# A change to a kernel

A Trainium2 kernel in raw Bass. Each change is traced through the code before it is run; then its result is given, and at the end why.

## The inputs

From the reference program:

~~~python
D_MODEL = 1024
BATCH = 1
SEQ = 512
DEPTH = 1
HEAD_DIM = 64
DSA_HEADS = 8
DSA_Q_RANK = 256
DSA_KV_RANK = 128
IDX_HEADS = 4
IDX_DIM = 64
DSA_TOPK_MAX = 256
MOBA_HEADS = 8
MOBA_BLOCK = 256
MOBA_TOPK = 3
D_FF = 2816
N_MOD = 9
DSA_Q_CHUNK = 128
MOBA_Q_CHUNK = 16
EPS = 1e-6
DSA_WIDTH = DSA_HEADS * HEAD_DIM
MOBA_WIDTH = MOBA_HEADS * HEAD_DIM
IN_SPLITS = (DSA_Q_RANK, DSA_KV_RANK, IDX_DIM, IDX_HEADS, MOBA_WIDTH, MOBA_WIDTH, MOBA_WIDTH, D_MODEL, D_MODEL)
IN_WIDTH = DSA_Q_RANK + DSA_KV_RANK + IDX_DIM + IDX_HEADS + 3 * MOBA_WIDTH + 2 * D_MODEL
kernel_name = "hybrid_dsa_moba_macaron_adaln"
_drawn_inputs = setup_inputs
def setup_inputs(seed: int = 0) -> dict:
    key = jax.random.key(seed)
    ks = jax.random.split(key, 32)
    def nrm(k, shape, scale):
        return jax.random.normal(k, shape, jnp.float32) * scale
    def gain(k, shape):
        return 1.0 + 0.02 * jax.random.normal(k, shape, jnp.float32)
    L = DEPTH
    return {
        "x": nrm(ks[0], (BATCH, SEQ, D_MODEL), 1.0),
        "c": nrm(ks[1], (BATCH, D_MODEL), 1.0),
        "w_ada": nrm(ks[2], (L, D_MODEL, N_MOD * D_MODEL), 0.1 * D_MODEL ** -0.5),
        "b_ada": nrm(ks[3], (L, N_MOD * D_MODEL), 0.01),
        "g_ffn1": gain(ks[4], (L, D_MODEL)),
        "w1_ffn1": nrm(ks[5], (L, D_MODEL, D_FF), D_MODEL ** -0.5),
        "w3_ffn1": nrm(ks[6], (L, D_MODEL, D_FF), D_MODEL ** -0.5),
        "w2_ffn1": nrm(ks[7], (L, D_FF, D_MODEL), D_FF ** -0.5),
        "g_mix": gain(ks[8], (L, D_MODEL)),
        "w_in": nrm(ks[9], (L, D_MODEL, IN_WIDTH), D_MODEL ** -0.5),
        "g_cq": gain(ks[10], (L, DSA_Q_RANK)),
        "g_ckv": gain(ks[11], (L, DSA_KV_RANK)),
        "g_kidx": gain(ks[12], (L, IDX_DIM)),
        "b_kidx": nrm(ks[13], (L, IDX_DIM), 0.01),
        "w_uq": nrm(ks[14], (L, DSA_Q_RANK, DSA_HEADS, HEAD_DIM), DSA_Q_RANK ** -0.5),
        "w_qidx": nrm(ks[15], (L, DSA_Q_RANK, IDX_HEADS, IDX_DIM), DSA_Q_RANK ** -0.5),
        "w_uk": nrm(ks[16], (L, DSA_KV_RANK, DSA_HEADS, HEAD_DIM), DSA_KV_RANK ** -0.5),
        "w_uv": nrm(ks[17], (L, DSA_KV_RANK, DSA_HEADS, HEAD_DIM), DSA_KV_RANK ** -0.5),
        "w_proj_dsa": nrm(ks[18], (L, DSA_WIDTH, D_MODEL), DSA_WIDTH ** -0.5),
        "w_proj_moba": nrm(ks[19], (L, MOBA_WIDTH, D_MODEL), MOBA_WIDTH ** -0.5),
        "w_out": nrm(ks[20], (L, D_MODEL, D_MODEL), D_MODEL ** -0.5),
        "g_ffn2": gain(ks[21], (L, D_MODEL)),
        "w1_ffn2": nrm(ks[22], (L, D_MODEL, D_FF), D_MODEL ** -0.5),
        "w3_ffn2": nrm(ks[23], (L, D_MODEL, D_FF), D_MODEL ** -0.5),
        "w2_ffn2": nrm(ks[24], (L, D_FF, D_MODEL), D_FF ** -0.5),
        "g_final": gain(ks[25], (D_MODEL,)),
    }
def setup_inputs(seed=0):
    import zlib
    import numpy as np
    out = dict(_drawn_inputs(seed))
    spreads = {}
    factors = {'g_ffn1': 2.668, 'g_ckv': 8.0, 'b_kidx': 2.989, 'g_ffn2': 7.078, 'g_final': 2.799}
    for name, (base, spread) in spreads.items():
        noise = np.random.default_rng([zlib.crc32(name.encode()), seed]).standard_normal(out[name].shape)
        drawn = base * np.exp(spread * noise) if base else spread * noise
        out[name] = __import__('jax').numpy.asarray(drawn.astype(out[name].dtype))
    for name, factor in factors.items():
        out[name] = (out[name] * factor).astype(out[name].dtype)
    return out
~~~

## The kernel

This version passes the check below. Parts that the changes do not touch are left out, as marked.

~~~python
from contextlib import ExitStack
import concourse.bass as bass
from concourse import mybir
F32 = mybir.dt.float32
F32R = mybir.dt.float32r
ALU = mybir.AluOpType
ACT = mybir.ActivationFunctionType
AX = mybir.AxisListType
P = 128
SEQ = 512
D_MODEL = 1024
D_FF = 2816
HEADS = 8
HEAD_DIM = 64
IDX_HEADS = 4
TOPK = 128
EPS = 1e-6
KD = D_MODEL // P
KF = D_FF // P
KH = KF // 2
QT = SEQ // P
HP = HEADS // 2
# ... lines 23 to 40 left out
def build_layer(nc, x_in, c_in, w_ada, b_ada, g_ffn1, w1_ffn1, w3_ffn1, w2_ffn1, g_mix, w_in, g_cq, g_ckv,
# ... lines 42 to 44 left out
    with ctx:
        base = -(-nc.sbuf_base // 64) * 64
        def at(name, shape, offset, dt=F32):
            return nc.alloc_sbuf_tensor_at(name, [P] + shape, dt, offset=base + offset)
        raw = [at(f"raw{r}", [KH * P], r * 5632) for r in range(RAW)]
        raw2 = [at(f"raw2_{b}", [KH * 2 * P], b * 2 * 5632) for b in range(2)]
        w_hi = [at(f"w_hi{r}", [KH * P], 22528 + r * 5632, F32R) for r in range(SPL)]
        w_lo = [at(f"w_lo{r}", [KH * P], 33792 + r * 5632, F32R) for r in range(SPL)]
        xT = at("xT", [KD, SEQ], 45056)
        h_hi = at("h_hi", [KD, SEQ], 61440, F32R)
        h_lo = at("h_lo", [KD, SEQ], 77824, F32R)
        big = 94208
        g_hi = at("g_hi", [KF, SEQ], big, F32R)
        g_lo = at("g_lo", [KF, SEQ], big + 45056, F32R)
        tmp = at("tmp", [4, SEQ], big + 90112)
        nrm = at("nrm", [4, SEQ], big + 81920)
        ada = at("ada", [2, KD, 2 * P], big + 98304)
        ada0 = at("ada0", [ADA_GROUPS, KD, 4 * P], big)
        x_tok = at("x_tok", [QT, D_MODEL], big + 98304)
        x_sq = at("x_sq", [QT, D_MODEL], 77824)
        mod_row = at("mod_row", [2, SEQ], big + 65536)
        dq = at("dq", [HP, SEQ], big)
        dk = at("dk", [HP, SEQ], big + 8192)
        dv = at("dv", [QT, SEQ], big + 16384)
        qi = at("qi", [2, SEQ], big + 24576)
        ki = at("ki", [SEQ], big + 28672)
        score = at("score", [3, SEQ], big + 30720)
        dist = at("dist", [SEQ], big + 36864)
        mq = at("mq", [HP, SEQ], big + 38912)
        mk = at("mk", [HP, SEQ], big + 47104)
        mv = at("mv", [QT, SEQ], big + 55296)
# ... lines 76 to 82 stand in the diff
        gate = [at(f"gate{g}", [SEQ], big + (75776 + 2048 * g if g < KD else 38912 + 2048 * (g - KD))) for g in range(2 * KD)]
        o_hi = [at(f"o_hi{p}", [SEQ], big + (92160 + 2048 * p if p < HP else 55296 + 2048 * (p - HP)), F32R)
                for p in range(2 * HP)]
        o_lo = [at(f"o_lo{p}", [SEQ], big + (100352 + 2048 * p if p < HP else (24576, 26624, 28672, 108544)[p - HP]), F32R)
                for p in range(2 * HP)]
        cq = at("cq", [2, SEQ], big + 75776)
        ckv = at("ckv", [SEQ], big + 79872)
        kiw = at("kiw", [SEQ], big + 81920)
        s_uq = at("s_uq", [2, SEQ], big + 83968)
        s_qidx = at("s_qidx", [2, 256], big + 88064)
        s_uk = at("s_uk", [SEQ], big + 90112)
        s_uv = at("s_uv", [SEQ], big + 92160)
        lat_r = at("lat_r", [2, SEQ], big + 108544)
        kn = at("kn", [QT, P], big + 112640)
        mrg = at("mrg", [2, 3, SEQ], big)
        out_tok = at("out_tok", [QT, D_MODEL], big + 98304)
        fin = at("fin", [2, SEQ], 61440)
        msc = big + 114688
        ident = at("ident", [P], msc)
        ones = at("ones", [P], msc + 512)
        cols = at("cols", [P], msc + 1024)
        rows = at("rows", [P], big + 81920)
        ada_acc = at("ada_acc", [2, P], msc + 1536)
        mods = at("mods", [N_MOD * KD], msc + 2560)
        c_act = at("c_act", [KD], msc + 2880)
        a_mul = at("a_mul", [3, KD], msc + 2944)
        o_mul = at("o_mul", [3, KD], msc + 3072)
        stats = at("stats", [QT, 6], msc + 3200)
        mean = at("mean", [QT, 2], msc + 3328)
        k_rstd = at("k_rstd", [QT, 2], msc + 3392)
        widx = at("widx", [QT, IDX_HEADS], msc + 3456)
        nmax = at("nmax", [4, 1], msc + 3520)
        psumq = at("psumq", [4, 1], msc + 3552)
        rsum = at("rsum", [4, 1], msc + 3584)
# ... lines 117 to 121 left out
        ps = ctx.enter_context(nc.psum_tensor("ps", [P, 8, SEQ], F32))
        B_SUM, B_MOD = 4, 5
# ... lines 124 to 133 left out
        unit_done = sem("unit_done")
# ... lines 135 to 167 left out
        evac = sem("evac")
# ... lines 169 to 181 left out
        vt_psum = sem("vt_psum")
        vt_done = sem("vt_done")
# ... lines 184 to 186 left out
        s_psum = sem("s_psum")
        s_used = sem("s_used")
        m_done = sem("m_done")
        e_done = sem("e_done")
        r_done = sem("r_done")
        p_done = sem("p_done")
        pt_psum = sem("pt_psum")
        pt_done = sem("pt_done")
        pv_done = sem("pv_done")
# ... lines 196 to 248 left out
        def split_hi(act, f, u4, j, nk):
# ... lines 250 to 256 left out
            nc.scalar.activation(tiles_of(w_hi[j % SPL], nk), raw_of(f, j, nk), ACT.Copy).then_inc(hi_done, 1)
# ... lines 258 to 275 left out
        def unit(bank, j, rhs_hi, rhs_lo, nk=KD, k0=0, start=True, stop=True):
            for kk in range(nk):
                last = mm3(bank, j, kk, rhs_hi[:, k0 + kk, :], rhs_lo[:, k0 + kk, :],
                           start and kk == 0, stop and kk == nk - 1)
            return last
# ... lines 281 to 285 left out
        def dve_square_sum(dve, n, k):
# ... lines 287 to 291 left out
            nc.vector.tensor_tensor(tmp[:, 2, :], tmp[:, 2 if k > 1 else 0, :], tmp[:, k % 2, :], ALU.add)\
                .then_inc(acc_done, 1)
        def pe_keep_busy(count):
            for _ in range(count):
                nc.tensor.matmul(ps[:, 7, 0:P], ident[:, :], ones[:, :], start=True, stop=True)
        def pe_token_sums(pe, n):
            pe.wait_ge(acc_done, 6 * n)
            pe.wait_ge(sq_done, KD * n)
            for t in range(QT):
                nc.tensor.matmul(ps[:, B_SUM, t:t + 1], tmp[:, 2, t * P:(t + 1) * P], ones[:, 0:1], start=True, stop=False)
                last = nc.tensor.matmul(ps[:, B_SUM, t:t + 1], tmp[:, (KD - 1) % 2, t * P:(t + 1) * P], ones[:, 0:1],
                                        start=False, stop=True)
            last.then_inc(sum_done, 1)
# ... lines 305 to 316 left out
        def act_sqrt(act, n):
# ... lines 318 to 321 left out
            nc.scalar.activation(rtok[:, :], ps[:, B_SUM, 0:QT] if n else tsum[:, :], ACT.Sqrt, bias=eps[:, :], scale=1.0 / D_MODEL)\
                .then_inc(sqrt_done, 1)
        def dve_diag(dve, dst, r, done_sem, count):
            nc.vector.reciprocal(r, r).then_inc(rstd_done, 1)
            dve.wait_ge(rstd_done, count)
            nc.vector.tensor_tensor(dst.rearrange("p (t n) -> p t n", t=QT), ident[:, :].unsqueeze(1).broadcast_to([P, QT, P]),
                                    r.unsqueeze(2).broadcast_to([P, QT, P]), ALU.mult).then_inc(done_sem, 1)
# ... lines 329 to 332 left out
        def dve_scaled(n, k):
            nc.vector.scalar_tensor_tensor(nrm[:, k % 4, :], ps[:, B_SUM, :], a_mul[:, n, k:k + 1], xT[:, k, :],
                                           ALU.mult, ALU.mult).then_inc(u_done, 1)
        def dve_low(dve, n, k):
            dve.wait_ge(hhi_done, KD * n + k + 1)
            nc.vector.scalar_tensor_tensor(h_lo[:, k, :], nrm[:, k % 4, :], mods[:, 24 * n + k:24 * n + k + 1],
                                           h_hi[:, k, :].bitcast(F32), ALU.add, ALU.subtract).then_inc(hlo_done, 1)
# ... lines 340 to 346 left out
        def act_h(act, n):
            act_sqrt(act, n)
            for k in range(KD):
                act.wait_ge(u_done, KD * n + k + 1)
                nc.scalar.activation(h_hi[:, k, :], nrm[:, k % 4, :], ACT.Identity,
                                     bias=mods[:, 24 * n + k:24 * n + k + 1]).then_inc(hhi_done, 1)
# ... lines 353 to 369 left out
        def pe_first_pair(pe, u, ready, at_, bank=0):
            lag = 4
            pe.wait_ge(lo_done, split(u))
            for kk in range(KD + lag):
                for q, k in ((0, kk), (1, kk - lag)):
# ... lines 375 to 378 left out
                    if 0 <= k < KD:
                        last = mm3(bank + q, u + q, k, h_hi[:, k, :], h_lo[:, k, :], k == 0, k == KD - 1)
                        if k == KD - 1:
                            last.then_inc(unit_done, 1)
# ... lines 383 to 423 left out
        def pe_token_major(pe, d, slot):
            pe.wait_ge(fin_done, d + 1)
            pe.wait_ge(g_done, 2 * KF + 2)
            for t in range(QT):
                last = nc.tensor.transpose(ps[:, 2 + slot, t * P:(t + 1) * P], fin[:, slot, t * P:(t + 1) * P], ident[:, :])
            last.then_inc(fin_psum, 1)
        def act_pair(act, f, i, jp, nk):
            u = U_UP[f] + 4 * i + 2 * jp
            pair = KF * f + 2 * i + jp
            act.wait_ge(unit_done, u + 1 + SPL)
            act.wait_ge(g_done, pair + 1)
# ... lines 435 to 437 left out
            act.wait_ge(g_done, pair + 1 + 2)
            nc.scalar.activation(g_hi[:, bass.ds(2 * i + jp, 1), :], tmp[:, 2 + jp:3 + jp, :],
                                 ACT.Copy).then_inc(ghi_done, 1)
# ... lines 441 to 446 left out
        def dve_pair(dve, f, i, jp, nk):
            pair = KF * f + 2 * i + jp
            for q in (2, 3):
                split_lo(dve, f, U_UP[f] // 4 + i + (jp == 1), (2 * jp + q) % 4, nk)
            dve.wait_ge(silu_done, pair + 1)
            dve.wait_ge(unit_done, U_UP[f] + 4 * i + 2 * jp + 2 + SPL)
            nc.vector.tensor_tensor(tmp[:, 2 + jp, :], tmp[:, jp, :], ps[:, 2 * jp + 1, :],
                                    ALU.mult).then_inc(g_done, 1)
            dve.wait_ge(ghi_done, pair + 1)
# ... lines 456 to 474 left out
        def act_final(act, d):
            if d >= 2:
                act.wait_ge(fin_psum, d - 1)
            nc.scalar.activation(fin[:, d % 2, :], xT[:, d, :], ACT.Copy, scale=cols[:, R_GF + d:R_GF + d + 1])\
# ... lines 479 to 481 left out
        def act_token_major(act, d):
            act.wait_ge(fin_psum, d + 1)
            nc.scalar.activation(out_tok[:, :, d * P:(d + 1) * P], ps[:, 2 + d % 2, :].rearrange("p (t n) -> p t n", t=QT),
                                 ACT.Copy).then_inc(fin_tok, 1)
        def residual(dve, n, d, bank):
            nc.vector.scalar_tensor_tensor(xT[:, d, :], ps[:, bank, :], o_mul[:, n, d:d + 1], xT[:, d, :],
                                           ALU.mult, ALU.add).then_inc(x_done, 1)
        def dve_down(dve, f):
            if f == 0:
                dve_gate(dve)
            for d in range(KD):
                lo_u(dve, U_DOWN[f] + 2 * d + 2)
                dve_square_sum(dve, 1 + 2 * f, d - 1)
                dve.wait_ge(unit_done, done(U_DOWN[f] + 2 * d + 1))
                residual(dve, 2 * f, d, d % 2)
                lo_u(dve, U_DOWN[f] + 2 * d + 3)
        def dve_gate(dve):
            dve.wait_ge(ada_used, 2 + 2 * KF)
            nc.vector.tensor_tensor(mods[:, 16:24], ps[:, B_MOD, 16:24], cols[:, 16:24], ALU.add).then_inc(mod_done, 1)
            dve.wait_ge(mod_done, 1)
            nc.vector.tensor_scalar(o_mul[:, 0, :], mods[:, 16:24], 0.5, 0.5, ALU.mult, ALU.add).then_inc(mod_done, 1)
            dve.wait_ge(mod_done, 2)
        def dve_mods(dve):
            dve.wait_ge(ada_used, 2 + N_MOD * KD - ADA_FIRST)
            nc.vector.tensor_tensor(mods[:, 24:72], ps[:, B_MOD, 24:72], cols[:, 24:72], ALU.add).then_inc(mod_done, 1)
            dve.wait_ge(mod_done, 3)
            nc.vector.tensor_scalar(o_mul[:, 1, :], mods[:, 40:48], 1.0, None, ALU.add).then_inc(mod_done, 1)
            nc.vector.tensor_scalar(o_mul[:, 2, :], mods[:, 64:72], 0.5, 0.5, ALU.mult, ALU.add).then_inc(mod_done, 1)
            for n, r in ((1, R_GM), (2, R_G2)):
# ... lines 511 to 529 stand in the diff
            return 3 * (r // 2) + 2 * (r % 2)
        block = ctx.enter_context(nc.Block())
        @block.sync
        def _(sp):
            load_rows(sp, ((R_C, c_in), (R_BADA, b_ada), (R_G1, g_ffn1), (R_GM, g_mix), (R_G2, g_ffn2)))
            for t in range(QT):
                sp.dma_start(x_tok[:, t, :], x_in[0, t * P:(t + 1) * P, :]).then_inc(x_in_done[t], 16)
            def ada_group(r):
                c = (r // 2) * 4 * P + (D_MODEL if r % 2 == 0 else 0)
                for half in range(2):
                    k = half * KD // 2
                    sp.dma_start(ada0[:, r, k:k + KD // 2, :], w_ada_v[:, k:k + KD // 2, c:c + 4 * P])\
                        .then_inc(ada0_in[r][half], 16)
            ada_group(0)
            ada_group(1)
            ada_group(2)
            ada_group(3)
            load_first(sp, 0)
            load_first(sp, 1)
            load_first(sp, 2)
            load_first(sp, 3)
            sp_ffn(sp, 0, 1)
            for q in range(4):
                load_cols(sp, U_LAT + q, q, w_in_v, q * P, 0, KD)
            for q in range(4):
                load_cols(sp, U_QKV + q, q, w_in_v, QKV_COL + q * P, 0, KD)
            sp.wait_ge(unit_done, done(U_LAT - 1))
            sp.dma_start(s_uq[:], w_uq[0].rearrange("(k p) h d -> p k (h d)", p=P)).then_inc(small_in, 16)
            sp.dma_start(s_qidx[:], w_qidx[0].rearrange("(k p) h d -> p k (h d)", p=P)).then_inc(small_in, 16)
# ... lines 559 to 573 left out
        def _(pe):
# ... lines 575 to 578 left out
            nc.tensor.transpose(ps[:, B_MOD, 0:N_ROWS], rows[0:N_ROWS, :], ident[0:N_ROWS, 0:N_ROWS]).then_inc(cols_psum, 1)
            for t in range(QT):
                pe.wait_ge(x_in_done[t], 16)
            for k in range(KD):
# ... lines 583 to 585 left out
                for t in range(QT):
                    last = nc.tensor.transpose(ps[:, bank, t * P:(t + 1) * P], x_tok[:, t, k * P:(k + 1) * P], ident[:, :])
                last.then_inc(xt_psum, 1)
            def group_row(r, first, last):
# ... lines 590 to 593 left out
                for k in range(first, last):
                    nc.tensor.matmul(ps[0:1, 6 + r % 2, :], c_act[:, k:k + 1], ada0[:, r, k, :], start=k == KD // 2, stop=False)
            def group_columns(r):
# ... lines 597 to 603 left out
                for q in range(4):
                    n = mod0_col(r) + q
                    last = nc.tensor.matmul(ps[:, B_MOD, n:n + 1], mod_row[0:1, r % 2, q * P:(q + 1) * P], ones[0:1, 0:1],
                                            start=True, stop=True)
                last.then_inc(ada0_sum, 1)
# ... lines 609 to 618 left out
            def single(u):
                pe.wait_ge(lo_done, split(u))
                if u >= U_LAT + 4:
                    pe.wait_ge(evac, u - U_LAT - 3)
                for kk in range(KD):
                    last = mm3(u % 4, u, kk, h_hi[:, kk, :], h_lo[:, kk, :], kk == 0, kk == KD - 1)
                last.then_inc(unit_done, 1)
# ... lines 626 to 631 left out
            for t in range(QT):
                for r in range(2):
                    nc.tensor.matmul(ps[:, 4, t:t + 1], lat_sq[:, r, t * P:(t + 1) * P], ones[:, 0:1], start=r == 0, stop=r == 1)
                last = nc.tensor.matmul(ps[:, 4, QT + t:QT + t + 1], lat_sq[:, 2, t * P:(t + 1) * P], ones[:, 0:1],
                                        start=True, stop=True)
            last.then_inc(lat_psum, 1)
            pe.wait_ge(evac, 4)
            for t in range(QT):
                last = nc.tensor.transpose(ps[:, 7, t * 68:(t + 1) * 68], kiw[0:68, t * P:(t + 1) * P], ident[0:68, 0:68])
            last.then_inc(lat_psum, 1)
# ... lines 642 to 649 left out
            for t in range(QT):
                last = nc.tensor.transpose(ps[:, 7, t * P:(t + 1) * P], kn[:, t, :], ident[:, :])
            last.then_inc(kn_psum, 1)
            pe.wait_ge(small_in, 64)
            pe.wait_ge(lat_dve, 14)
            for n in range(14):
# ... lines 656 to 658 left out
                if n < 6:
                    for r in range(2):
                        w = s_qidx[:, r, n * P:(n + 1) * P] if n < 2 else s_uq[:, r, (n - 2) * P:(n - 1) * P]
                        last = nc.tensor.matmul(ps[:, bank, :], w, cq[:, r, :], start=r == 0, stop=r == 1)
                elif n < 10:
                    last = nc.tensor.matmul(ps[:, bank, :], s_uk[:, (n - 6) * P:(n - 5) * P], ckv[:, :], start=True, stop=True)
                else:
                    last = nc.tensor.matmul(ps[:, bank, :], ckv[:, (n - 10) * P:(n - 9) * P], s_uv[:, :], start=True, stop=True)
                last.then_inc(prj_psum, 1)
            single(U_QKV + 6)
            pe.wait_ge(prj_free, 14)
            pe.wait_ge(lat_dve, 15)
            n = 0
            for c in range(1, QT):
                for h in range(IDX_HEADS):
                    if n >= 3:
                        pe.wait_ge(is_relu, n - 2)
                    o = 64 * (h % 2)
                    nc.tensor.matmul(ps[:, 4 + n % 3, 0:(c + 1) * P], qi[o:o + 64, h // 2, c * P:(c + 1) * P],
                                     ki[o:o + 64, 0:(c + 1) * P], start=True, stop=True).then_inc(is_psum, 1)
                    n += 1
            for q in range(7, 12):
                single(U_QKV + q)
            def value_tile(t):
                if t == 0:
                    pe.wait_ge(evac, 16)
                if t >= 2:
                    pe.wait_ge(vt_done, t - 1)
                for hp in range(HP):
                    last = nc.tensor.transpose(ps[:, B_O[t % 2], hp * P:(hp + 1) * P], mvT[:, hp, t * P:(t + 1) * P], ident[:, :])
                last.then_inc(vt_psum, 1)
            def gate_tile(i):
                g, kk = i // KD, i % KD
                if kk == 0:
                    pe.wait_ge(lo_done, split(U_GATE + g))
                    if g < 2:
                        pe.wait_ge(is_relu, 3 * IDX_HEADS)
                    else:
                        pe.wait_ge(evac, 16 + g - 1)
# ... lines 698 to 746 stand in the diff
                    pe.wait_ge(evac, 31 + q)
                else:
                    pe.wait_ge(mg_free, 2 * (q - 1))
                for half in (1, 0):
                    for kk in range(HP):
                        tile = (1 - half) * HP + kk
                        pe.wait_ge(olo_done, 2 * HP if half == 0 else HP)
                        last = mm3(4 * half + q % 2, q, half * HP + kk, o_hi[tile][:, :], o_lo[tile][:, :], kk == 0, kk == HP - 1)
                last.then_inc(unit_done, 1)
            pe_first_pair(pe, U_OUT, ylo_done, 0, OUT_BANK[0])
            for q in range(2, KD):
                pe.wait_ge(lo_done, split(U_OUT + q))
                if q < 4:
                    pe.wait_ge(mg_free, 2 * KD)
                else:
                    pe.wait_ge(x_done, 2 * KD + q - 3)
                unit(OUT_BANK[q % 4], q, h_hi, h_lo).then_inc(unit_done, 1)
            pe_sum(pe, 2)
            pe_ffn(pe, 1)
            pe_keep_busy(8)
            pe_token_sums(pe, 3)
            pe_token_major(pe, KD - 1, (KD - 1) % 2)
        @block.scalar
        def _(act):
            load_rows(act, ((R_CQ, g_cq), (R_CKV, g_ckv)))
            act.dma_start(rows[R_GF:R_GF + KD, :], g_final.rearrange("(r n) -> r n", n=P)).then_inc(s_rows, 16)
            for r, src in ((R_GK, g_kidx), (R_BK, b_kidx)):
                for half in range(2):
                    act.dma_start(rows[r:r + 1, 64 * half:64 * half + 64], src).then_inc(s_rows, 16)
            act.wait_ge(cols_done, 1)
            nc.scalar.activation(c_act[:, :], cols[:, R_C:R_C + KD], ACT.Silu).then_inc(cact_done, 1)
            for t in range(QT):
                act.wait_ge(x_in_done[t], 16)
                nc.scalar.activation(x_sq[:, t, :], x_tok[:, t, :], ACT.Square,
                                     accum_out=tsum[:, t:t + 1]).then_inc(tok_sum, 1)
            act_sqrt(act, 0)
            for k in range(0, KD, 2):
                act.wait_ge(xt_psum, k + 1)
                nc.scalar.activation(xT[:, k, :], ps[:, k % 4, :], ACT.Copy).then_inc(x_even, 1)
            def row_copy(r):
                act.wait_ge(row_psum, r + 1)
                nc.scalar.activation(mod_row[0:1, r % 2, :], ps[0:1, 6 + r % 2, :], ACT.Copy).then_inc(row_copied, 1)
            row_copy(0)
            row_copy(1)
            for k in range(KD):
                act.wait_ge(u_done, k + 1)
                act.wait_ge(mod0_done, mod0_before(2 if k < 4 else 4))
                nc.scalar.activation(h_hi[:, k, :], nrm[:, k % 4, :], ACT.Identity, bias=mods[:, k:k + 1]).then_inc(hhi_done, 1)
# ... lines 795 to 804 left out
            def copy_out(u, dst, func=ACT.Copy, scale=1.0):
                act.wait_ge(unit_done, done(u))
                nc.scalar.activation(dst, ps[:, u % 4, :], func, scale=scale).then_inc(evac, 1)
            def relus():
                n = 0
                for c in range(1, QT):
                    for h in range(IDX_HEADS):
                        act.wait_ge(is_psum, n + 1)
                        if n >= 3:
                            act.wait_ge(is_acc, n - 2)
                        nc.scalar.activation(relu[:, n % 3, 0:(c + 1) * P], ps[:, 4 + n % 3, 0:(c + 1) * P], ACT.Relu,
                                             scale=(IDX_HEADS * 64) ** -0.5).then_inc(is_relu, 1)
                        n += 1
            lat = [cq[:, 0, :], cq[:, 1, :], ckv[:, :], kiw[:, :]]
            for q in range(16):
                if q == 11:
                    relus()
                u = U_LAT + q
                hi_u(act, u + 2)
                if q < 4:
                    copy_out(u, lat[q])
                else:
                    hp = (q - 4) % HP
                    dst = (mq, mk, mvT)[(q - 4) // HP]
                    if q == 12:
                        act.wait_ge(prj_psum, 14)
                    copy_out(u, dst[:, hp, :], scale=HEAD_DIM ** -0.5 if q < 8 else 1.0)
                if q == 6:
                    act.wait_ge(lat_psum, 1)
                    for r, width in ((0, 256), (1, P)):
                        nc.scalar.activation(lat_rt[:, r, :], ps[:, 4, r * QT:(r + 1) * QT], ACT.Sqrt, bias=eps[:, :],
# ... lines 836 to 864 stand in the diff
                for g in (q, KD + q):
                    nc.scalar.activation(gate[g][:, :], gate[g][:, :], ACT.Sigmoid).then_inc(sg_done, 1)
            act.wait_ge(evac, 32)
            sigmoids(0)
            for q in range(KD):
                hi_u(act, U_MERGE + q + 2)
                if q < KD - 1:
                    sigmoids(q + 1)
                act.wait_ge(mg_y, q + 1)
                nc.scalar.activation(h_hi[:, q, :], mrg[:, q % 2, 2, :], ACT.Copy).then_inc(yhi_done, 1)
            for q in range(KD):
                if q == KD - 1:
                    act_warm(act, ACT.Sqrt)
                act_square(act, 2, q)
                hi_u(act, U_OUT + q + 2)
            act_h(act, 2)
            pairs(act, 1, act_pair)
            act_down(act, 1)
            act.wait_ge(sum_done, 3)
            nc.scalar.activation(rtok[:, :], ps[:, B_SUM, 0:QT], ACT.Sqrt, bias=eps[:, :], scale=1.0 / D_MODEL)\
                .then_inc(sqrt_done, 1)
            act_token_major(act, KD - 1)
            act.wait_ge(rstd_done, 6)
            act.wait_ge(fin_tok, KD)
            for t in (0, 2):
                nc.scalar.activation(out_tok[:, t, :], out_tok[:, t, :], ACT.Copy, scale=rtok[:, t:t + 1]).then_inc(fin_act, 1)
        @block.vector
        def _(dve):
            dve.sem_inc(lo_done, RAW)
            dve.sem_inc(g_done, 2)
            dve.sem_inc(tk_step, 3)
# ... lines 896 to 906 left out
            def ada_chain(r):
                dve.wait_ge(ada0_in[r][0], 16)
                nc.vector.tensor_scalar(ada0[:, r, 0, :], ada0[:, r, 0, :], c_act[:, 0:1], None, ALU.mult).then_inc(dve_ada, 1)
                for k in range(1, KD // 2):
                    dve.wait_ge(dve_ada, KD // 2 * r + k)
                    nc.vector.scalar_tensor_tensor(ada0[:, r, k, :], ada0[:, r, k, :], c_act[:, k:k + 1], ada0[:, r, k - 1, :],
                                                   ALU.mult, ALU.add).then_inc(dve_ada, 1)
            def mods0(r):
                dve.wait_ge(ada0_sum, r + 1)
                n, k = mod0_col(r), 4 * (r // 2)
                nc.vector.tensor_tensor(mods[:, n:n + 4], ps[:, B_MOD, n:n + 4], cols[:, n:n + 4], ALU.add).then_inc(mod0_done, 1)
                if r % 2 == 0:
                    dve.wait_ge(mod0_done, mod0_before(r) + 1)
                    nc.vector.scalar_tensor_tensor(a_mul[:, 0, k:k + 4], mods[:, n:n + 4], 1.0,
                                                   cols[:, R_G1 + k:R_G1 + k + 4], ALU.add, ALU.mult).then_inc(mod0_done, 1)
# ... lines 922 to 955 left out
            nc.vector.tensor_scalar(k_rstd[:, :, 0], mean[:, :, 1], EPS, None, ALU.add).then_inc(lat_dve, 1)
# ... lines 957 to 960 left out
            nc.vector.reciprocal(k_rstd[:, :, 1], k_rstd[:, :, 0]).then_inc(lat_dve, 1)
            dve.wait_ge(lat_dve, 11)
            for t in range(QT):
                for half in range(2):
                    last = nc.vector.tensor_scalar(kn[:, t, 64 * half:64 * half + 64], kw[:, t, 0:64], mean[:, t, 0:1],
                                                   k_rstd[:, t, 1:2], ALU.subtract, ALU.mult)
            last.then_inc(lat_dve, 1)
# ... lines 968 to 970 left out
            for r in range(2):
                nc.vector.scalar_tensor_tensor(cq[:, r, :], cq[:, r, :], cols[:, R_CQ + r:R_CQ + r + 1], ps[:, 4, :],
                                               ALU.mult, ALU.mult)
            nc.vector.scalar_tensor_tensor(ckv[:, :], ckv[:, :], cols[:, R_CKV:R_CKV + 1], ps[:, 6, :],
                                           ALU.mult, ALU.mult).then_inc(lat_dve, 1)
# ... lines 976 to 978 left out
            nc.vector.tensor_scalar(ki[:, :], ps[:, 7, :], cols[:, R_GK:R_GK + 1], cols[:, R_BK:R_BK + 1],
                                    ALU.mult, ALU.add).then_inc(lat_dve, 1)
            dst = [qi[:, 0, :], qi[:, 1, :]] + [dq[:, r, :] for r in range(HP)] + [dk[:, r, :] for r in range(HP)] \
                + [dv[:, r, :] for r in range(QT)]
            for n in range(14):
                dve.wait_ge(prj_psum, n + 1)
                if 2 <= n < 6:
                    nc.vector.tensor_scalar(dst[n], ps[:, 4 + n % 3, :], HEAD_DIM ** -0.5, None, ALU.mult).then_inc(prj_free, 1)
# ... lines 987 to 990 left out
            for c in range(1, QT):
                w = (c + 1) * P
                for h in range(IDX_HEADS):
                    sc = score[:, c - 1, 0:w]
                    dve.wait_ge(is_relu, n + 1)
                    if h == 0:
                        nc.vector.tensor_scalar(sc, relu[:, n % 3, 0:w], widx[:, c, 0:1], None, ALU.mult).then_inc(is_acc, 1)
                    else:
                        dve.wait_ge(is_acc, n)
                        nc.vector.scalar_tensor_tensor(sc, relu[:, n % 3, 0:w], widx[:, c, h:h + 1], sc,
                                                       ALU.mult, ALU.add).then_inc(is_acc, 1)
                    n += 1
            def select(i):
                for c in range(3):
                    dve.wait_ge(tk_step, 3 * i + 1 + c)
                    row = score[:, c, 0:(c + 2) * P]
                    if i % 2 == 0:
                        nc.vector.max(max8[:, c, :], row).then_inc(tk_step, 1)
                    else:
                        nc.vector.match_replace(row, max8[:, c, :], row, TAKEN).then_inc(tk_step, 1)
            dve.wait_ge(causal_done, 3)
            selected = 0
            for q in range(7, 12):
                for i in range(3):
                    select(selected)
                    selected += 1
                lo_u(dve, U_QKV + q + 2)
            def mask():
                tk = 3 + 6 * 16
                dve.wait_ge(tk_step, tk)
                for c in range(3):
                    w = (c + 2) * P
                    nc.vector.tensor_scalar(score[:, c, 0:w], score[:, c, 0:w], TAKEN, MASKED, ALU.not_equal, ALU.mult)\
                        .then_inc(tk_step, 1)
                for c in range(3):
                    w = (c + 2) * P
# ... lines 1027 to 1072 stand in the diff
                dve.wait_ge(unit_done, done(U_MERGE + q))
                dve.wait_ge(sg_done, 2 * q + 2)
                m = mrg[:, q % 2]
                nc.vector.tensor_tensor(m[:, 0, :], ps[:, q % 2, :], gate[q][:, :], ALU.mult).then_inc(mg_free, 1)
                nc.vector.tensor_tensor(m[:, 1, :], ps[:, 4 + q % 2, :], gate[KD + q][:, :], ALU.mult).then_inc(mg_free, 1)
                dve.wait_ge(mg_free, 2 * q + 2)
                nc.vector.tensor_tensor(m[:, 2, :], m[:, 0, :], m[:, 1, :], ALU.add).then_inc(mg_y, 1)
                dve.wait_ge(yhi_done, q + 1)
                nc.vector.tensor_tensor(h_lo[:, q, :], m[:, 2, :], h_hi[:, q, :].bitcast(F32), ALU.subtract).then_inc(ylo_done, 1)
            for q in range(KD):
                dve_square_sum(dve, 2, q - 1)
                dve.wait_ge(unit_done, done(U_OUT + q))
                residual(dve, 1, q, OUT_BANK[q % 4])
                lo_u(dve, U_OUT + q + 2)
            dve_h(dve, 2)
            pairs(dve, 1, dve_pair)
            dve_down(dve, 1)
            dve.wait_ge(sqrt_done, 4)
            nc.vector.reciprocal(rtok[:, :], rtok[:, :]).then_inc(rstd_done, 1)
            dve.wait_ge(rstd_done, 6)
            dve.wait_ge(fin_tok, KD)
            for t in (1, 3):
                nc.vector.tensor_scalar(out_tok[:, t, :], out_tok[:, t, :], rtok[:, t:t + 1], None, ALU.mult).then_inc(fin_dve, 1)
        @block.gpsimd
        def _(pool):
            nc.gpsimd.memset(ident[:, :], 1.0).then_inc(const_step, 1)
            pool.wait_ge(const_step, 1)
            nc.gpsimd.affine_select(out=ident[:, :], in_=ident[:, :], compare_op=ALU.is_equal, fill=0.0, base=0,
                                    pattern=[[-1, P]], channel_multiplier=1).then_inc(const_done, 1)
            def column_tile(a, last_out, step, at_, wait_last=None):
                nc.gpsimd.tensor_tensor(a, a, c_act[:, :].unsqueeze(2).broadcast_to([P, KD, P]), ALU.mult)\
                    .then_inc(step, 1)
                for r, m in enumerate((4, 2)):
                    pool.wait_ge(step, at_ + r + 1)
                    nc.gpsimd.tensor_tensor(a[:, 0:m, :], a[:, 0:m, :], a[:, m:2 * m, :], ALU.add).then_inc(step, 1)
# ... lines 1108 to 1110 left out
                return nc.gpsimd.tensor_tensor(last_out, a[:, 0, :], a[:, 1, :], ALU.add)
# ... lines 1112 to 1127 left out
            for r, src in enumerate((cq[:, 0, :], cq[:, 1, :], ckv[:, :])):
                pool.wait_ge(evac, r + 1)
                nc.gpsimd.tensor_tensor(lat_sq[:, r, :], src, src, ALU.mult).then_inc(lsq_done, 1)
# ... lines 1131 to 1153 left out
~~~

## The check

Each version is built for the chip and then run in the instruction-level simulator with its race detector on. The run must end, and the outputs must be finite and agree with the reference within bounds. A version can fail by a data race, a semaphore race, a deadlock, NaN or inf, wrong values, a read of memory that it has not written, or a refusal by the build. The simulator fills memory that was never written with NaN and refuses most reads of bytes that still belong to an earlier tile.

## Change 1, to the kernel above

~~~diff
--- before.py
+++ after.py
@@ -76,7 +76,7 @@
         mvT = at("mvT", [HP, SEQ], big + 92160)
         lat_sq = at("lat_sq", [3, SEQ], big + 63488)
         relu = at("relu", [3, SEQ], big + 63488)
-        prob = [at(f"prob{i}", [SEQ], big + (63488, 65536, 67584, 110592)[i]) for i in range(4)]
+        prob = [at(f"prob{i}", [2, SEQ], big + (63488, 110592)[i]) for i in range(2)]
         probT = at("probT", [2, SEQ], big + 69632)
         kw = at("kw", [QT, 68], big + 71680)
         max8 = at("max8", [3, 8], big + 73728)
@@ -511,19 +511,19 @@
                 nc.vector.scalar_tensor_tensor(a_mul[:, n, :], mods[:, 24 * n + 8:24 * n + 16], 1.0, cols[:, r:r + KD],
                                                ALU.add, ALU.mult).then_inc(mod_done, 1)
             dve.wait_ge(mod_done, 7)
-        steps = [(b, hp, e, c) for b in range(2) for hp in range(HP) for e in range(2) for c in range(QT)]
+        steps = [(b, hp, c) for b in range(2) for hp in range(HP) for c in range(QT)]
         NST = len(steps)
         B_S, B_T, B_O = (0, 1), (2, 3), (6, 7)
         OUT_BANK = (2, 3, 0, 1)
         GATE_TILES = 2 * KD * KD
         gate_tiles, given = [], 0
-        for n in range(NST + 5):
-            take = min(3 if n < 18 else 2 if n < 46 else 1, GATE_TILES - given)
+        for m in range(NST + 3):
+            take = min(4, GATE_TILES - given)
             gate_tiles.append(range(given, given + take))
             given += take
         assert given == GATE_TILES
         def gates_ended(n):
-            return [i // KD for i in gate_tiles[n] if i % KD == KD - 1] if 0 <= n < NST + 5 else []
+            return [i // KD for i in gate_tiles[n] if i % KD == KD - 1] if 0 <= n < NST + 3 else []
         def mod0_col(r):
             return (KD if r % 2 == 0 else 0) + 4 * (r // 2)
         def mod0_before(r):
@@ -698,49 +698,55 @@
                 last = mm3(4 + g % 2, g, kk, h_hi[:, kk, :], h_lo[:, kk, :], kk == 0, kk == KD - 1)
                 if kk == KD - 1:
                     last.then_inc(unit_done, 1)
-            def scores(n):
-                b, hp, e, c = steps[n]
+            def scores(m):
+                b, hp, c = steps[m]
                 q, k = ((mq, mk), (dq, dk))[b]
-                if n >= 2:
-                    pe.wait_ge(s_used, n - 1)
-                o = 64 * e
-                nc.tensor.matmul(ps[:, B_S[n % 2], 0:(c + 1) * P], q[o:o + 64, hp, c * P:(c + 1) * P],
-                                 k[o:o + 64, hp, 0:(c + 1) * P], start=True, stop=True).then_inc(s_psum, 1)
-            def transposes(n):
-                c = steps[n][3]
-                pe.wait_ge(p_done, n + 1)
-                if n >= 2:
-                    pe.wait_ge(pt_done, n - 1)
-                for s in range(c + 1):
-                    last = nc.tensor.transpose(ps[:, B_T[n % 2], s * P:(s + 1) * P], prob[n % 4][:, s * P:(s + 1) * P], ident[:, :])
-                last.then_inc(pt_psum, 1)
-            def values(n):
-                b, hp, e, c = steps[n]
+                if m == 0:
+                    pe.wait_ge(evac, 14)
+                pe.wait_ge(s_used, 2 * m)
+                for e in range(2):
+                    o = 64 * e
+                    nc.tensor.matmul(ps[:, B_S[e], 0:(c + 1) * P], q[o:o + 64, hp, c * P:(c + 1) * P],
+                                     k[o:o + 64, hp, 0:(c + 1) * P], start=True, stop=True).then_inc(s_psum, 1)
+            def transposes(m):
+                c = steps[m][2]
+                for e in range(2):
+                    pe.wait_ge(p_done, 2 * m + e + 1)
+                    if m:
+                        pe.wait_ge(pt_done, 2 * m + e - 1)
+                    for s in range(c + 1):
+                        last = nc.tensor.transpose(ps[:, B_T[e], s * P:(s + 1) * P], prob[m % 2][:, e, s * P:(s + 1) * P],
+                                                   ident[:, :])
+                    last.then_inc(pt_psum, 1)
+            def values(m):
+                b, hp, c = steps[m]
                 v = (mv, dv)[b]
                 pair = HP * b + hp
-                pe.wait_ge(pt_done, n + 1)
-                if n == 0:
+                pe.wait_ge(pt_done, 2 * m + 2)
+                if m == 0:
                     pe.wait_ge(vt_done, QT)
-                if pair >= 2 and e == 0 and c == 0:
+                if pair >= 2 and c == 0:
                     pe.wait_ge(olo_done, pair - 1)
                 for s in range(c + 1):
-                    last = nc.tensor.matmul(ps[64 * e:64 * e + 64, B_O[pair % 2], c * P:(c + 1) * P],
-                                            v[:, s, hp * P + 64 * e:hp * P + 64 * e + 64], probT[:, n % 2, s * P:(s + 1) * P],
-                                            start=s == 0, stop=s == c)
+                    for e in range(2):
+                        last = nc.tensor.matmul(ps[64 * e:64 * e + 64, B_O[pair % 2], c * P:(c + 1) * P],
+                                                v[:, s, hp * P + 64 * e:hp * P + 64 * e + 64], probT[:, e, s * P:(s + 1) * P],
+                                                start=s == 0, stop=s == c)
                 last.then_inc(pv_done, 1)
-            for n in range(NST + 5):
-                if n < NST:
-                    scores(n)
-                for i in gate_tiles[n][:2]:
+            for m in range(NST + 3):
+                if m < NST:
+                    scores(m)
+                for i in gate_tiles[m][:2]:
                     gate_tile(i)
-                if 3 <= n < NST + 3:
-                    transposes(n - 3)
-                for i in gate_tiles[n][2:]:
+                if m < 2:
+                    value_tile(2 * m)
+                    value_tile(2 * m + 1)
+                if 2 <= m < NST + 2:
+                    values(m - 2)
+                if 1 <= m < NST + 1:
+                    transposes(m - 1)
+                for i in gate_tiles[m][2:]:
                     gate_tile(i)
-                if n < QT:
-                    value_tile(n)
-                if 4 <= n < NST + 4:
-                    values(n - 4)
             for q in range(KD):
                 pe.wait_ge(lo_done, split(U_MERGE + q))
                 if q < 2:
@@ -836,29 +842,32 @@
                                              scale=1.0 / width).then_inc(lat_act, 1)
                     act.wait_ge(lat_dve, 10)
                     nc.scalar.activation(k_rstd[:, :, 0], k_rstd[:, :, 0], ACT.Sqrt).then_inc(lat_act, 1)
-            def exps(n):
-                c = steps[n][3]
-                act.wait_ge(m_done, n + 1)
-                nc.scalar.activation(prob[n % 4][:, 0:(c + 1) * P], prob[n % 4][:, 0:(c + 1) * P], ACT.Exp,
-                                     bias=nmax[:, n % 4, :], accum_out=psumq[:, n % 4, :]).then_inc(e_done, 1)
-            def copies(n):
-                c = steps[n][3]
-                act.wait_ge(pt_psum, n + 1)
-                if n >= 2:
-                    act.wait_ge(pv_done, n - 1)
-                nc.scalar.activation(probT[:, n % 2, 0:(c + 1) * P], ps[:, B_T[n % 2], 0:(c + 1) * P], ACT.Copy)\
-                    .then_inc(pt_done, 1)
+            def exps(m):
+                c = steps[m][2]
+                act.wait_ge(m_done, m + 1)
+                for e in range(2):
+                    p = prob[m % 2][:, e, 0:(c + 1) * P]
+                    nc.scalar.activation(p, p, ACT.Exp, bias=nmax[:, 2 * (m % 2) + e, :],
+                                         accum_out=psumq[:, 2 * (m % 2) + e, :]).then_inc(e_done, 1)
+            def copies(m):
+                c = steps[m][2]
+                if m:
+                    act.wait_ge(pv_done, m)
+                for e in range(2):
+                    act.wait_ge(pt_psum, 2 * m + e + 1)
+                    nc.scalar.activation(probT[:, e, 0:(c + 1) * P], ps[:, B_T[e], 0:(c + 1) * P], ACT.Copy)\
+                        .then_inc(pt_done, 1)
             def o_high(pair):
-                act.wait_ge(pv_done, 8 * (pair + 1))
+                act.wait_ge(pv_done, QT * (pair + 1))
                 nc.scalar.activation(o_hi[pair][:, :], ps[:, B_O[pair % 2], :], ACT.Copy).then_inc(ohi_done, 1)
-            for n in range(NST + 5):
-                if 3 <= n < NST + 3:
-                    copies(n - 3)
-                if n < NST:
-                    exps(n)
-                if n >= 12 and (n - 12) % 8 == 0:
-                    o_high((n - 12) // 8)
-                for g in gates_ended(n - 1):
+            for m in range(NST + 3):
+                if m < NST:
+                    exps(m)
+                if m >= 6 and (m - 6) % QT == 0:
+                    o_high((m - 6) // QT)
+                if 1 <= m < NST + 1:
+                    copies(m - 1)
+                for g in gates_ended(m - 1):
                     hi_u(act, U_GATE + g + 2)
                     nc.scalar.activation(gate[g][:, :], ps[:, 4 + g % 2, :], ACT.Copy).then_inc(evac, 1)
             def sigmoids(q):
@@ -1027,46 +1036,54 @@
                     dve.wait_ge(tk_step, tk + 1 + c)
                     nc.vector.tensor_tensor(score[:, c, 0:w], score[:, c, 0:w], dist[:, SEQ - w:SEQ], ALU.add).then_inc(tk_step, 1)
                 dve.wait_ge(tk_step, tk + 6)
-            def biased(n):
-                b, hp, e, c = steps[n]
+            def biased(m):
+                b, hp, c = steps[m]
                 w = (c + 1) * P
-                slope = 2.0 ** (-8.0 * (2 * hp + e + 1) / HEADS)
                 d = score[:, c - 1, 0:w] if b and c else dist[:, SEQ - w:SEQ]
-                dve.wait_ge(s_psum, n + 1)
-                if n >= 4:
-                    dve.wait_ge(pt_psum, n - 3)
-                nc.vector.scalar_tensor_tensor(prob[n % 4][:, 0:w], d, slope, ps[:, B_S[n % 2], 0:w],
-                                               ALU.mult, ALU.add).then_inc(s_used, 1)
-                dve.wait_ge(s_used, n + 1)
-                nc.vector.tensor_reduce(nmax[:, n % 4, :], prob[n % 4][:, 0:w], AX.X, ALU.max, negate=True).then_inc(m_done, 1)
-            def normalise(n):
-                w = (steps[n][3] + 1) * P
-                dve.wait_ge(e_done, n + 1)
-                nc.vector.reciprocal(rsum[:, n % 4, :], psumq[:, n % 4, :]).then_inc(r_done, 1)
-                dve.wait_ge(r_done, n + 1)
-                nc.vector.tensor_scalar(prob[n % 4][:, 0:w], prob[n % 4][:, 0:w], rsum[:, n % 4, :], None,
-                                        ALU.mult).then_inc(p_done, 1)
+                if m >= 2:
+                    dve.wait_ge(pt_psum, 2 * m - 2)
+                for e in range(2):
+                    slope = 2.0 ** (-8.0 * (2 * hp + e + 1) / HEADS)
+                    dve.wait_ge(s_psum, 2 * m + e + 1)
+                    nc.vector.scalar_tensor_tensor(prob[m % 2][:, e, 0:w], d, slope, ps[:, B_S[e], 0:w],
+                                                   ALU.mult, ALU.add).then_inc(s_used, 1)
+                dve.wait_ge(s_used, 2 * m + 2)
+                nc.vector.tensor_reduce(nmax[:, 2 * (m % 2):2 * (m % 2) + 2, 0], prob[m % 2][:, :, 0:w], AX.X, ALU.max,
+                                        negate=True).then_inc(m_done, 1)
+            def normalise(m):
+                w = (steps[m][2] + 1) * P
+                i = 2 * (m % 2)
+                dve.wait_ge(e_done, 2 * m + 2)
+                nc.vector.reciprocal(rsum[:, i:i + 2, 0], psumq[:, i:i + 2, 0]).then_inc(r_done, 1)
+                dve.wait_ge(r_done, m + 1)
+                for e in range(2):
+                    p = prob[m % 2][:, e, 0:w]
+                    nc.vector.tensor_scalar(p, p, rsum[:, i + e, :], None, ALU.mult).then_inc(p_done, 1)
             def o_low(pair):
                 dve.wait_ge(ohi_done, pair + 1)
                 nc.vector.tensor_tensor(o_lo[pair][:, :], ps[:, B_O[pair % 2], :], o_hi[pair][:, :].bitcast(F32),
                                         ALU.subtract).then_inc(olo_done, 1)
             dve.wait_ge(dist_done, 2)
-            for n in range(NST + 5):
-                if n == NST // 2:
+            for m in range(NST + 3):
+                if m == NST // 2:
+                    while selected < 2 * TOPK // 8:
+                        select(selected)
+                        selected += 1
                     mask()
-                if n < NST:
-                    biased(n)
-                if 1 <= n < NST + 1:
-                    normalise(n - 1)
-                if n >= 12 and (n - 12) % 8 == 0:
-                    o_low((n - 12) // 8)
-                if n < QT:
-                    dve.wait_ge(vt_psum, n + 1)
-                    nc.vector.tensor_copy(mv[:, n, :], ps[:, B_O[n % 2], :]).then_inc(vt_done, 1)
+                if m < NST:
+                    biased(m)
+                if m < 2:
+                    for t in (2 * m, 2 * m + 1):
+                        dve.wait_ge(vt_psum, t + 1)
+                        nc.vector.tensor_copy(mv[:, t, :], ps[:, B_O[t % 2], :]).then_inc(vt_done, 1)
                 if selected < 2 * TOPK // 8:
                     select(selected)
                     selected += 1
-                for g in gates_ended(n - 1):
+                if m < NST:
+                    normalise(m)
+                if m >= 6 and (m - 6) % QT == 0:
+                    o_low((m - 6) // QT)
+                for g in gates_ended(m - 1):
                     lo_u(dve, U_GATE + g + 2)
             for q in range(KD):
                 lo_u(dve, U_MERGE + q + 2)
~~~

### Trace

1. Hunks in order.
- Allocation: four `prob` tiles of [SEQ] become two of [2, SEQ], at big+63488 and big+110592, 4096 bytes each.
- Schedule: `steps` drops `e`, NST goes from 64 to 32, gate tiles come 4 per trip over NST+3 = 35 trips.
- PE: `scores`, `transposes`, `values` handle both heads per trip; banks B_S[e], B_T[e], B_O[pair%2]; new `evac` 14 wait; order is scores(m), two gate tiles, value tiles (m<2), values(m-2), transposes(m-1), two gate tiles.
- ACT: `exps`, `copies`, `o_high` recounted; order is exps(m), o_high, copies(m-1), gate evacuation. The unchanged context lines show no `unit_done` wait before the gate copy outside `hi_u`, whose body is left out.
- DVE: `biased`, `normalise` per pair of heads, one reduce into two `nmax` columns, `normalise(m)` moves into trip m, leftover selects run before `mask()`.

2. Layout. prob0 covers big+63488..67584, below probT at 69632, over `relu` as before. prob1 covers big+110592..114688 and ends exactly at `msc`. It overlaps `lat_r` (108544..112640), as the old prob3 did, and now also `kn` (112640..114688). PE reads `kn` in the `kn_psum` transposes; biased(1) writes prob1 after `s_psum` 3, a later PE matmul, and the Trainium skill (PSUM — Partial Sum Buffer) states that matmuls start and complete in program order. `o_lo[7]` at 108544..110592 ends where prob1 begins. No clash.

3. Scores against the score banks. `s_used` now rises twice per trip; scores(m) waits for 2m, the count after biased(m-1) has read both banks. At m=0 the wait is for 0. Banks 0 and 1 were last read by `copy_out` at q=12 and 13 if U_LAT%4 is 0 (the defining line is left out); those are `evac` 13 and 14, so `pe.wait_ge(evac, 14)` fits. The two matmuls sit in different row tiles (partitions 0 and 64) but write different banks. Sound.

4. Transposes, copies, values. transposes(m) waits `p_done` 2m+e+1 and `pt_done` 2m+e-1; copies(m-1) head e produces 2(m-1)+e+1 = 2m+e-1, the reader of that bank. copies(m) waits `pv_done` m, which is values(m-1), the last reader of `probT`. values(m) waits 2m+2, both copies. The two groups in values write partitions 0..63 and 64..127 of one bank, different quadrants, so `start=s == 0` on one leaves the other's bits alone. biased(m) waits `pt_psum` 2m-2, the end of transposes(m-2) on the same prob slot. `nmax` and `psumq` slot m%2 were last used in trip m-2, whose normalise fed those transposes. All close.

5. Output pairs. o_high(pair) runs at m = 6+4·pair and waits `pv_done` 4(pair+1): values(3) is issued in PE trip 5 for pair 0; pair 7 falls at m=34, the last trip, wait 32. values(8) at trip 10 needs `olo_done` 1, made in trip 6. Selects: 15 before the loop, 16 in trips 0..15, one in the `while`, total 32, matching `tk = 3 + 6 * 16` = 99 = 3 + 3·32.

6. Gate schedule. 128 tiles at 4 per trip fill trips 0..31. Gate g holds tiles 8g..8g+7, so it spans trips 2g and 2g+1, and its last tile 8g+7 is the fourth of trip 2g+1, in `gate_tiles[m][2:]`, the very last PE work of that trip, after transposes(2g). Its completion raises `unit_done`.

7. Who orders the gate copy? ACT copies gate g in trip m = 2g+2: `hi_u(act, U_GATE + g + 2)` and then `activation(gate[g], ps[:, 4 + g % 2, :], ACT.Copy)`. The explicit waits of that trip: exps(2g+2) waits `m_done` 2g+3, which needs biased(2g+2), which needs `s_psum` 4g+5 from scores(2g+2). PE issues scores(2g+2) after all of trip 2g+1, and matmuls complete in program order. The gate's last matmul has therefore finished. For g=15, m=32: no exps, but copies(31) waits `pt_psum` 63 from transposes(31) in PE trip 32, after trip 31. Ordered in both cases.

8. Is there a cycle through the weight split? Gate g at kk=0 (trip 2g, first slice) waits `lo_done` split(U_GATE+g) and `evac` 16+g-1, the copy of gate g-2 (count 17+(g-2)). Both the copy of gate g-2 and `hi_u`/`lo_u` for gate g sit in trip 2(g-2)+2 = 2g-2 of ACT and DVE. ACT's trip 2g-2 needs copies(2g-3): transposes(2g-3) from PE trip 2g-2, before trip 2g. The bodies of `hi_u` and `lo_u` are left out; by the two-slot ring they wait for unit g-2, ended in trip 2g-3. No cycle there.

9. Cycle inside a trip. DVE trip m: biased(m), normalise(m) waits `e_done` 2m+2. ACT trip m starts with exps(m), needing only biased(m); ACT's trip m-1 needs transposes(m-2) (PE trip m-1, needing normalise(m-2)) and values(m-3). PE trip m: values(m-2) needs copies(m-2) from ACT trip m-1; transposes(m-1) needs normalise(m-1). o_low in DVE trip 6 needs o_high, just after exps(6). Trip 0: PE value_tile(0), (1) wait `evac` 16 only; DVE waits `vt_psum` 1, 2 before normalise(0). Trip 1: value_tile(2) waits `vt_done` 1, value_tile(3) `vt_done` 2. Every wait points backward.

10. Bank 2/3 first use and mq/mk. transposes(0) follows value_tile(0)'s `evac` 16, covering copy_outs to banks 2, 3 and all of `mq`, `mk` (`evac` 5..12, already under 14). values(0) waits `vt_done` 4 before writing bank 6.

11. Gate tiles overwrite live data? gate[8..15] lie at big+38912.., over `mq` and `mk`. gate[8] is copied in ACT trip 18, after scores(18); MoBA scores end at m=15. gate[g<8] at 75776..92160 holds dead latent buffers; gate 0 is copied in trip 2. `o_hi[0]` at 92160 overlays `mvT`, read by trip 1, written in trip 6. `o_hi[4]` overlays `mv`, written in trip 22 after values(19). `o_lo[4..6]` overlay `qi`, `ki`, not `score` at 30720. Clear.

12. Operands. The reduce reads [128, 2, w] over X and writes `nmax[:, i:i+2, 0]`, shape [128, 2]; the reciprocal uses matching [128, 2] slices, fp32 in SBUF. Same-engine reads are guarded: `s_used` 2m+2, `r_done` m+1. The two normalise multiplies touch disjoint halves. Back-to-back Exp instructions write separate `psumq` columns; exps(m)'s write to `psumq` follows the reciprocal of m-2 through `m_done`, since biased(m) waits on transposes(m-2).

13. Weighing. Counts, banks and overlays all agree, and no cycle appears. The riskiest new access is biased(1) writing prob1 over `kn`, closed by `dve.wait_ge(s_psum, 2 * m + e + 1)` on a matmul issued after the `kn` transposes; next is the gate copy, closed by `act.wait_ge(m_done, m + 1)`. The forecast is a pass.

Verdict before the run: it passes the check (chance of passing: 72 in 100).

### Result

The version passed the check. It also gave the right result on a Trainium2 chip.

## Why change 1 passed

A near version failed with a data race:

~~~text
PsumBankConflict: PSUM bank conflict (core 0): PE WRITE(ps) and the earlier Activation READ(ps) both use PSUM bank 1, partitions 0-31, and nothing orders them: the earlier instruction is Activation instruction #224 and engine PE is only synchronized with Activation instructions through #223.
Prior Instruction I-4216 : ACT Activation wait:S[unit_done]>=76 out=[dt.float32@mvT_81_set+512:[[2048, 128], [1, 512]]] in=[dt.float32@ps_set+512:[[4096, 128], [1, 512]], 0, 1, 0] func=ActivationFunctionType.Copy  update:S[evac]++1
[cut]
~~~

From that version to this one:

~~~diff
--- before.py
+++ after.py
@@ -702,4 +702,6 @@
                 b, hp, c = steps[m]
                 q, k = ((mq, mk), (dq, dk))[b]
+                if m == 0:
+                    pe.wait_ge(evac, 14)
                 pe.wait_ge(s_used, 2 * m)
                 for e in range(2):
@@ -869,5 +871,4 @@
                     hi_u(act, U_GATE + g + 2)
                     nc.scalar.activation(gate[g][:, :], ps[:, 4 + g % 2, :], ACT.Copy).then_inc(evac, 1)
-            o_high(2 * HP - 1)
             def sigmoids(q):
                 for g in (q, KD + q):
@@ -1085,5 +1086,4 @@
                 for g in gates_ended(m - 1):
                     lo_u(dve, U_GATE + g + 2)
-            o_low(2 * HP - 1)
             for q in range(KD):
                 lo_u(dve, U_MERGE + q + 2)
~~~

The tightest place was the first trip of `scores`. The old loop wrote one score bank per trip. The new one writes `B_S[0]` and `B_S[1]` together at m=0, where `pe.wait_ge(s_used, 2 * m)` asks for 0 and orders nothing.

The message names bank 1 and an ACT Copy into `mvT` at offset 512, waiting on `unit_done`. That is `copy_out` at q=13 (hp=1), the 14th `evac` increment. Without the new wait, the last `evac` wait on PE before that point is likely the one in `single`, `u - U_LAT - 3` = 12 at q=15, and `evac` 16 comes only later, in `value_tile(0)`. The message has PE ordered with ACT through #223, one short of #224. The printed part does not name the PE write. In the code, the two `single` units after the one this copy reads use banks 2 and 3, so the next PE write to bank 1 is `scores(0)` with e=1.

`pe.wait_ge(evac, 14)` covers exactly that copy. The two lines that the diff removes, `o_high(2 * HP - 1)` and `o_low(2 * HP - 1)`, read bank 7 and do not touch bank 1. The rule comes from the Trainium skill, PSUM — Partial Sum Buffer: two engines in one bank and quadrant at once collide, so accesses are guarded by bank. The message agrees.

In the starting kernel, bank 1 was first written by `scores(1)`, after `value_tile(0)` had waited for `evac` 16. The near version on a chip: not run.

The trace in hindsight. Step 3 decided it: `evac` 13 and 14 are the last readers of banks 0 and 1. It rested on the left-out U_LAT; the message settles that, showing the `mvT` copy at offset 512 reading bank 1, which is q=13.

Step 8 stands: gate g-2 spans trips 2g-4 and 2g-3, so it ends in trip 2g-3, as the step says. It rested on the left-out bodies of `hi_u` and `lo_u`; the pass shows no cycle there. Step 13 ranked prob1 over `kn` as riskiest, while the near version failed on bank 1.

To carry over. When a loop is changed to write two PSUM banks per trip, check its first trip, where the counted wait is 0. Each bank written there needs a wait that covers its last reader from the earlier phase, directly or through a later instruction or another engine, issued before the matmul.
